# A change to a kernel

A Trainium2 kernel in Tile. Each change is traced through the code before it is run; then its result is given, and at the end why.

## The inputs

From the reference program:

~~~python
D_MODEL = 1024
BATCH = 1
SEQ = 256
DEPTH = 4
CHUNK = 64
N_MIXERS = 3
NORM_EPS = 1e-6
N_SUBLAYER_NORMS = 6
HG_EXPAND = 128
HG_HEADS = D_MODEL // HG_EXPAND
HG_F_DIM = HG_HEADS * HG_EXPAND
HG_V_DIM = D_MODEL // HG_HEADS
HG_BLOCK = 16
HG_MID = HG_BLOCK // 2
DA_HEAD_DIM = 64
DA_HEADS = D_MODEL // (2 * DA_HEAD_DIM)
DA_Q_BLOCK = 128
POOL_WINDOWS = (2, 4, 8, 16)
POOL_GROUPS = len(POOL_WINDOWS)
POOL_GROUP_DIM = D_MODEL // POOL_GROUPS
D_FF = 2816
N_A = (DEPTH + 2) // 3
N_B = (DEPTH + 1) // 3
N_C = DEPTH // 3
kernel_name = "hybrid_hgrn2_diffattn_pool_macaron"
_drawn_inputs = setup_inputs
def setup_inputs(seed: int = 0) -> dict:
    key = jax.random.key(seed)
    ks = jax.random.split(key, 18)
    f32 = jnp.float32
    def dense(k, shape, fan_in):
        return jax.random.normal(k, shape, f32) * fan_in ** -0.5
    def gain(k, shape, s=0.05):
        return 1.0 + s * jax.random.normal(k, shape, f32)
    G, C = POOL_GROUPS, POOL_GROUP_DIM
    return {
        "x": jax.random.normal(ks[0], (BATCH, SEQ, D_MODEL), f32),
        "norm_gains": gain(ks[1], (DEPTH, N_SUBLAYER_NORMS, D_MODEL)),
        "ffn1_w_in": dense(ks[2], (DEPTH, D_MODEL, 2 * D_FF), D_MODEL),
        "ffn1_w_out": dense(ks[3], (DEPTH, D_FF, D_MODEL), D_FF),
        "ffn2_w_in": dense(ks[4], (DEPTH, D_MODEL, 2 * D_FF), D_MODEL),
        "ffn2_w_out": dense(ks[5], (DEPTH, D_FF, D_MODEL), D_FF),
        "hgrn_w_in": dense(ks[6], (N_A, D_MODEL, 2 * HG_F_DIM + 2 * D_MODEL), D_MODEL),
        "hgrn_gnorm": gain(ks[7], (N_A, HG_V_DIM)),
        "hgrn_w_out": dense(ks[8], (N_A, D_MODEL, D_MODEL), D_MODEL),
        "hgrn_lb_raw": 0.5 * jax.random.normal(ks[9], (DEPTH, HG_F_DIM), f32),
        "diff_w_in": dense(ks[10], (N_B, D_MODEL, 3 * D_MODEL), D_MODEL),
        "diff_lambda": 0.1 * jax.random.normal(ks[11], (N_B, 4, DA_HEAD_DIM), f32),
        "diff_subln": gain(ks[12], (N_B, 2 * DA_HEAD_DIM)),
        "diff_w_out": dense(ks[13], (N_B, D_MODEL, D_MODEL), D_MODEL),
        "pool_w_in": dense(ks[14], (N_C, D_MODEL, D_MODEL), D_MODEL),
        "pool_w_group": dense(ks[15], (N_C, G, C, C), C),
        "pool_scale": gain(ks[16], (N_C, D_MODEL), 0.1),
        "pool_w_out": dense(ks[17], (N_C, D_MODEL, D_MODEL), D_MODEL),
    }
def setup_inputs(seed=0):
    import zlib
    import numpy as np
    out = dict(_drawn_inputs(seed))
    spreads = {}
    factors = {}
    for name, (base, spread) in spreads.items():
        noise = np.random.default_rng([zlib.crc32(name.encode()), seed]).standard_normal(out[name].shape)
        drawn = base * np.exp(spread * noise) if base else spread * noise
        out[name] = __import__('jax').numpy.asarray(drawn.astype(out[name].dtype))
    for name, factor in factors.items():
        out[name] = (out[name] * factor).astype(out[name].dtype)
    return out
~~~

## The kernel

This version passes the check below.

~~~python
import math
from contextlib import ExitStack
import numpy as np
import concourse.bass as bass
import concourse.tile as tile
from concourse import mybir
F32 = mybir.dt.float32
F32R = mybir.dt.float32r
BF16 = mybir.dt.bfloat16
U32 = mybir.dt.uint32
AF = mybir.ActivationFunctionType
ALU = mybir.AluOpType
AX = mybir.AxisListType
P = 128
D = 1024
KD = D // P
SEQ = 256
NT = SEQ // P
DEPTH = 4
DFF = 2816
FC = 256
NFC = DFF // FC
EPS = 1e-6
HEADS = 8
HP = HEADS // 2
LEVELS = (16, 32, 64)
WINDOWS = (2, 4, 8, 16)
DA_LAYER = 1
LAM_INIT = 0.8 - 0.6 * math.exp(-0.3 * DA_LAYER)
MASKED = 1e30
PIECES = 10
OUTS = 6
RAWS = 3
LAG = 100
C_IDENT = 0
C_TRI = 128
C_MASK = C_TRI + 768
C_DIST = C_MASK + 256
C_BAND = C_DIST + 384
C_ALL = C_BAND + 12 * 128
def constants():
    c = np.zeros((P, C_ALL), np.float32)
    s = np.arange(P)[:, None]
    t = np.arange(P)[None, :]
    c[:, C_IDENT:C_IDENT + P] = s == t
    same = (s // 16) == (t // 16)
    tri = [same * ((s <= t).astype(np.float32) - (s <= 16 * (t // 16) + 8))]
    for ln in LEVELS:
        mid = (t // (2 * ln)) * 2 * ln + ln
        tri.append(np.where(t >= mid, (s >= mid) & (s <= t), (s > t) & (s < mid)))
    tri += [s > t, s <= t]
    c[:, C_TRI:C_TRI + 768] = np.concatenate(tri, 1)
    one = same & (s <= t)
    masks = [one]
    for ln in LEVELS[:2]:
        left = np.concatenate([(s >= g) & (s < g + ln) & np.ones((1, ln), bool)
                               for g in range(0, P, 2 * ln)], 1)
        masks.append(left)
    c[:, C_MASK:C_MASK + 256] = np.concatenate(masks, 1)
    for tile_, col, n in ((0, 0, P), (1, P, 2 * P)):
        q = tile_ * P + np.arange(P)[:, None]
        k = np.arange(n)[None, :]
        dist = np.abs(q - k).astype(np.float32)
        c[:, C_DIST + col:C_DIST + col + n] = np.where(k // 64 <= q // 64, dist, MASKED)
    for g, w in enumerate(WINDOWS):
        for b, (qs, ks) in enumerate(((0, 0), (P, P), (P, 0))):
            tq = qs + t
            sk = ks + s
            cnt = np.minimum(tq + 1, w).astype(np.float32)
            band = ((sk <= tq) & (sk > tq - w)) / cnt - (sk == tq)
            col = C_BAND + (g * 3 + b) * P
            c[:, col:col + P] = band
    return c
def grouped(w, cols):
    out = []
    for runs in cols:
        a = np.concatenate([w[..., a:b] for a, b in runs], -1)
        a = a.reshape(w.shape[:-2] + (2, 4, P, 512))
        out.append(np.moveaxis(a, -2, -3))
    a = np.stack(out, -5)
    return np.ascontiguousarray(a.reshape(a.shape[:-2] + (2048,)))
def paired(w):
    a = w.reshape(w.shape[:-2] + (w.shape[-2] // 256, 2, P, D))
    a = np.moveaxis(a, -2, -3)
    return np.ascontiguousarray(a.reshape(a.shape[:-2] + (2 * D,)))
FFN_COLS = [((c * FC, c * FC + FC), (DFF + c * FC, DFF + c * FC + FC)) for c in range(NFC)]
HG_COLS = []
for _p in range(HP):
    for _a, _b in ((1, 3), (0, 2)):
        HG_COLS.append(((_a * D + _p * 256, _a * D + _p * 256 + 256),
                        (_b * D + _p * 256, _b * D + _p * 256 + 256)))
DA_COLS = [((p * 256, p * 256 + 256), (D + p * 256, D + p * 256 + 256)) for p in range(HP)]
DA_COLS.insert(0, ((2 * D, 2 * D + 512),))
DA_COLS.append(((2 * D + 512, 3 * D),))
POOL_COLS = [((0, 512),), ((512, 1024),)]
class Trunk:
    def __init__(self, ctx, tc, a, out, plan):
        self.ctx, self.tc, self.nc, self.a, self.out = ctx, tc, tc.nc, a, out
        self.plan = plan
        pool = lambda name, bufs=1, **kw: ctx.enter_context(tc.tile_pool(name=name, bufs=bufs, **kw))
        psum = bass.MemoryType.PSUM
        self.fix = pool("fix")
        self.raw = pool("raw", RAWS)
        self.wp = pool("wp", PIECES)
        self.xp = pool("xp", 2)
        self.hp = pool("hp", 16)
        self.gp = pool("gp", 1)
        self.nm = pool("nm", 1)
        self.sm = pool("sm", 4)
        self.accp = pool("accp", 2, space=psum)
        self.s1p = pool("s1p", 2, space=psum)
        self.trp = pool("trp", 2, space=psum)
        self.pending, self.block, self.turns = [], 0, []
        self.units, self.loaded, self.ready, self.live, self.place = [], [], [], {"in": 0, "out": 0}, None
    def room(self, kind):
        if kind == "in":
            return self.live["in"] + 2 <= PIECES
        return kind == self.place and self.live["out"] + 2 <= OUTS
    def fetch(self, parts=1):
        src, kind, gain = self.units.pop(0)
        r = self.raw.tile([P, 2048], F32, name="raw")
        for n in range(parts):
            s = slice(n * 2048 // parts, (n + 1) * 2048 // parts)
            self.nc.sync.dma_start(r[:, s], src[:, s])
        self.loaded.append((r, kind, gain))
    def pump(self):
        nc = self.nc
        while True:
            did = False
            while self.units and len(self.loaded) < RAWS:
                self.fetch()
                did = True
            if self.loaded and self.room(self.loaded[0][1]):
                r, kind, gain = self.loaded.pop(0)
                pool, bufs = (self.wp, PIECES) if kind == "in" else (self.mx, OUTS)
                unit = []
                low = self.tc.high_priority(offset=-LAG)
                low.__enter__()
                for j in range(2):
                    wh = pool.tile([P, 1024], F32R, name="wh", bufs=bufs)
                    wl = pool.tile([P, 1024], F32R, name="wl", bufs=bufs)
                    x = r[:, j * 1024:(j + 1) * 1024]
                    if gain is None:
                        nc.scalar.copy(wh, x)
                        nc.vector.tensor_sub(wl, x, wh.bitcast(F32))
                    else:
                        for k in range(2):
                            s, g = slice(k * 512, k * 512 + 512), self.gains[:, gain + 2 * j + k:gain + 2 * j + k + 1]
                            nc.scalar.activation(wh[:, s], x[:, s], AF.Copy, scale=g)
                            nc.vector.scalar_tensor_tensor(wl[:, s], x[:, s], g, wh[:, s].bitcast(F32),
                                                           op0=ALU.mult, op1=ALU.subtract)
                    unit.append((wh, wl))
                low.__exit__(None, None, None)
                self.ready.append((unit, kind))
                self.live["in" if kind == "in" else "out"] += 2
                did = True
            if not did:
                return
    def take(self, n):
        while len(self.ready) < n:
            k = len(self.ready)
            self.pump()
            assert len(self.ready) > k, "weight buffers"
        got, self.ready = self.ready[:n], self.ready[n:]
        return [u for u, _ in got]
    def free(self, n, kind="in"):
        self.live[kind] -= 2 * n
        self.pump()
    def in_units(self, w, i, j, n):
        g = (i * 3 + j // 2) * KD
        return [[(w[c, 0], "in", g), (w[c, 1], "in", g + 4)] for c in range(n)]
    def passes(self, out, left, lc, right, rc, start, stop):
        (ah, al), (bh, bl) = left, right
        trio = ((ah, bh), (ah, bl), (al, bh))
        for i, (x, y) in enumerate(trio):
            self.nc.tensor.matmul(out, lhsT=x[:, lc], rhs=y[:, rc],
                                  start=start and i == 0, stop=stop and i == 2)
    def project(self, t, units):
        ps = self.s1p.tile([P, 512], F32, name="s1")
        pieces = [p for u in units for p in u]
        for k in range(KD):
            self.passes(ps, self.xT[t], slice(k * P, (k + 1) * P), pieces[k // 2],
                        slice((k % 2) * 512, (k % 2) * 512 + 512), k == 0, k == KD - 1)
        return ps
    def emit_out(self, acc, hT, unit, first, last, js=range(2)):
        if last:
            for n in range(2):
                for j in range(2):
                    self.passes(acc[:, n * 512:(n + 1) * 512], hT, slice(j * P, (j + 1) * P), unit[j],
                                slice(n * 512, (n + 1) * 512), False, j == 1)
            return
        for j in js:
            for a, b in ((0, 0), (0, 1), (1, 0)):
                for n in range(2):
                    s = slice(n * 512, (n + 1) * 512)
                    self.nc.tensor.matmul(acc[:, s], lhsT=hT[a][:, j * P:(j + 1) * P], rhs=unit[j][b][:, s],
                                          start=first and j + a + b == 0, stop=False)
    def transposed(self, srcs):
        ps = self.trp.tile([P, 512], F32, name="tr")
        for j, s in enumerate(srcs):
            self.nc.tensor.transpose(ps[:, j * P:(j + 1) * P], s, self.ident)
        return ps
    def split_T(self, src):
        nc = self.nc
        ps = self.transposed([src[:, :P], src[:, P:]])
        hh = self.hp.tile([P, 256], F32R, name="hT")
        hl = self.hp.tile([P, 256], F32R, name="hT")
        nc.scalar.copy(hh, ps[:, :256])
        nc.vector.tensor_sub(hl, ps[:, :256], hh.bitcast(F32))
        return hh, hl
    def rsqrt(self, ss, n, post=1.0):
        nc, sm = self.nc, self.sm
        x, o = sm.tile([P, 2], F32, name="rx"), sm.tile([P, 2], F32, name="ro")
        w = ss[0].shape[1]
        x, o, scale = x[:, :w], o[:, :w], 1.0 / (post * post)
        if len(ss) > 1:
            nc.gpsimd.tensor_add(x, ss[0], ss[1])
            ss = [x]
        nc.gpsimd.tensor_scalar(x, ss[0], scale / n, scale * EPS, op0=ALU.mult, op1=ALU.add)
        nc.gpsimd.tensor_tensor(o, x, self.power[:, :w], op=ALU.pow)
        return o
    def pre(self, t):
        nc = self.nc
        xh = self.xp.tile([P, D], F32R, name="xTh")
        xl = self.xp.tile([P, D], F32R, name="xTl")
        for n in range(2):
            s = slice(n * 512, (n + 1) * 512)
            ps = self.transposed([self.h[t][:, n * 512 + j * P:n * 512 + (j + 1) * P] for j in range(4)])
            with self.tc.high_priority():
                nc.scalar.copy(xh[:, s], ps)
                nc.vector.tensor_sub(xl[:, s], ps, xh[:, s].bitcast(F32))
        self.xT[t] = (xh, xl)
    def factors(self, t):
        junk = self.nm.tile([P, D], BF16, name="junk")
        ss = self.sm.tile([P, 1], F32, name="ss")
        self.nc.scalar.activation(junk, self.h[t], AF.Square, accum_out=ss)
        self.rs[t] = self.rsqrt([ss], D)
    def residual(self, t, acc, gpost, last, half):
        nc = self.nc
        with self.tc.high_priority():
            junk = self.nm.tile([P, D], BF16, name="junk")
            tt = self.nm.tile([P, D], F32, name="tt")
            ss = self.sm.tile([P, 2], F32, name="ss2")
            for n in range(2):
                a = slice(n * 512, n * 512 + 512)
                nc.scalar.activation(junk[:, a], acc[:, a], AF.Square, accum_out=ss[:, n:n + 1])
                nc.vector.tensor_mul(tt[:, a], acc[:, a], gpost[:, a])
            r = self.rsqrt([ss[:, 0:1], ss[:, 1:2]], D, half)
            h = self.h[t]
            for n in range(4):
                s = slice(n * 256, (n + 1) * 256)
                nc.vector.scalar_tensor_tensor(h[:, s], tt[:, s], r, h[:, s], op0=ALU.mult, op1=ALU.add)
                if last:
                    (nc.sync, nc.scalar)[n % 2].dma_start(self.out[0, t * P:(t + 1) * P, s], h[:, s])
        if not last:
            self.turns.append(t)
    def turn(self):
        while self.turns:
            t = self.turns.pop(0)
            self.pre(t)
            self.factors(t)
    def run(self):
        nc, a = self.nc, self.a
        for kind, i, j in self.plan:
            self.units += getattr(self, kind + "_units")(i, j)
        self.h, self.xT, self.rs = [], [None] * NT, [None] * NT
        self.ident = self.fix.tile([P, P], F32, name="ident")
        nc.scalar.dma_start(self.ident, a["consts"][:, C_IDENT:C_IDENT + P])
        self.gains = self.fix.tile([P, DEPTH * 3 * KD], F32, name="gains")
        nc.scalar.dma_start(self.gains, a["pre_gains"])
        self.power = self.fix.tile([P, 2], F32, name="power")
        nc.gpsimd.memset(self.power, -0.5)
        for t in range(NT):
            h = self.fix.tile([P, D], F32, name=f"h{t}")
            for n in range(2):
                s = slice(n * 512, (n + 1) * 512)
                nc.sync.dma_start(h[:, s], a["x"][0, t * P:(t + 1) * P, s])
            self.h.append(h)
            if t == 0:
                self.fetch(2)
                self.fetch(2)
        self.pre(0)
        self.factors(0)
        self.pump()
        self.pre(1)
        self.factors(1)
        if any(k == "hgrn" and i > 0 for k, i, j in self.plan):
            self.lower_bound()
        for n, (kind, i, j) in enumerate(self.plan):
            gpost = self.gp.tile([P, D], F32, name="gpost")
            nc.sync.dma_start(gpost, a["post_gains"][i, j // 2].partition_broadcast(P))
            half = 1.0 if j == 2 else 0.5
            self.close = lambda t, acc: self.residual(t, acc, gpost, n + 1 == len(self.plan), half)
            with self.tc.tile_pool(name=kind, bufs=1) as self.mx:
                getattr(self, kind)(i, j)
    def ffn_units(self, i, j):
        w = "ffn1" if j == 0 else "ffn2"
        a, b = self.a[w + "_w_in"][i], self.a[w + "_w_out"][i]
        ins = self.in_units(a, i, j, NFC)
        u = []
        for c in range(NFC + 1):
            if c < NFC:
                u += ins[c]
            if c:
                u.append((b[c - 1], (i, j), None))
        return u
    def glu(self, t, ps):
        nc = self.nc
        sig = self.mx.tile([P, FC], F32, name="sig")
        hh = self.mx.tile([P, FC], F32, name="hh", bufs=2)
        r = self.rs[t]
        nc.scalar.activation(sig, ps[:, :FC], AF.Sigmoid, scale=r)
        nc.vector.scalar_tensor_tensor(sig, ps[:, :FC], r, sig, op0=ALU.mult, op1=ALU.mult)
        nc.vector.scalar_tensor_tensor(hh, ps[:, FC:], r, sig, op0=ALU.mult, op1=ALU.mult)
        return hh
    def ffn(self, i, j):
        self.place = (i, j)
        acc, left = [None, None], {}
        hT, win, wout = {}, {}, {}
        def used(key, kind):
            left[key] = left.get(key, 0) + 1
            if left[key] == NT:
                self.free(1 if kind == "out" else 2, kind)
        def first(c, t):
            if c not in win:
                win[c] = self.take(2)
                if c:
                    wout[c - 1], = self.take(1)
            ps = self.project(t, win[c])
            used(("in", c), "in")
            g = self.glu(t, ps)
            self.turn()
            return g
        def second(c, t, js=range(2)):
            if c == 0:
                acc[t] = self.accp.tile([P, D], F32, name="acc")
            if c not in wout:
                wout[c], = self.take(1)
            self.emit_out(acc[t], hT[c, t], wout[c], c == 0, c == NFC - 1, js)
            if 1 in js:
                used(("out", c), "out")
        e = NFC - 1
        todo = "p00 p10 t00 p01 t10 p11 t01 s00 t11 s01"
        for c in range(2, e):
            todo += f" p{c}0 p{c}1 t{c}0"
            todo += f" s{c - 1}0 s{c - 1}1 t{c}1" if c < e - 1 else f" t{c}1"
        for t in range(NT):
            todo += f" p{e}{t} s{e - 2}{t} a{e - 1}{t} t{e}{t} b{e - 1}{t} s{e}{t} c0{t}"
        g = {}
        for step in todo.split():
            what, c, t = step[0], int(step[1:-1]), int(step[-1])
            if what == "p":
                g[c, t] = first(c, t)
            elif what == "t":
                hT[c, t] = self.split_T(g.pop((c, t)))
            elif what in "sab":
                second(c, t, {"s": (0, 1), "a": (0,), "b": (1,)}[what])
            else:
                self.close(t, acc[t])
        self.place = None
    def later(self, key, stage, lag=1):
        self.pending.append((key, self.block + lag, stage))
    def tick(self):
        self.block += 1
        due = sorted((x for x in self.pending if x[1] <= self.block), key=lambda x: x[0])
        self.pending = [x for x in self.pending if x[1] > self.block]
        for key, _, stage in due:
            after, lag = stage() or (None, 0)
            if after is not None:
                self.later(key, after, lag)
    def mix_out(self, oT):
        units = self.take(4)
        for t in range(NT):
            acc = self.accp.tile([P, D], F32, name="acc")
            for p in range(4):
                while (p, t) not in oT:
                    self.tick()
                self.emit_out(acc, oT[p, t], units[p], p == 0, p == 3)
                if t == NT - 1:
                    self.free(1)
                elif p < 3:
                    self.tick()
                if p == 1:
                    self.turn()
            self.close(t, acc)
            self.tick()
    def head_norm(self, o, gate):
        nc = self.nc
        junk = self.nm.tile([P, D], BF16, name="junk")
        ss = self.sm.tile([P, 2], F32, name="hss")
        for h in range(2):
            s = slice(h * P, (h + 1) * P)
            nc.scalar.activation(junk[:, s], o[:, s], AF.Square, accum_out=ss[:, h:h + 1])
        r = self.rsqrt([ss], P)
        on = self.mx.tile([P, 256], F32, name="on")
        for h in range(2):
            s = slice(h * P, (h + 1) * P)
            nc.vector.scalar_tensor_tensor(on[:, s], o[:, s], r[:, h:h + 1], gate[:, s],
                                           op0=ALU.mult, op1=ALU.mult)
        return on
    def hgrn_units(self, i, j):
        a, b = self.a["hgrn_w_in"][i // 3], self.a["hgrn_w_out"][i // 3]
        u = sum(self.in_units(a, i, j, 2 * HP), [])
        return u + [(b[p], "in", None) for p in range(4)]
    def lower_bound(self):
        nc = self.nc
        dram = self.ctx.enter_context(self.tc.tile_pool(name="dram", bufs=1, space=bass.MemoryType.DRAM))
        self.lbs = dram.tile([2, D], F32, name="lbs")
        raw = self.fix.tile([P, DEPTH, 8], F32, name="lbraw")
        nc.sync.dma_start(raw, self.a["hgrn_lb_raw"].rearrange("l (p j) -> p l j", j=8))
        m = self.fix.tile([P, 8], F32, name="lbm")
        nc.vector.tensor_max(m, raw[:, 0], raw[:, 1])
        nc.vector.tensor_max(m, m, raw[:, 2])
        nc.vector.tensor_max(m, m, raw[:, 3])
        for l in range(DEPTH):
            nc.vector.tensor_sub(raw[:, l], raw[:, l], m)
        nc.scalar.activation(raw, raw, AF.Exp)
        up = self.fix.tile([P, 8], F32, name="lbup")
        nc.vector.tensor_add(up, raw[:, 1], raw[:, 2])
        nc.vector.tensor_add(up, up, raw[:, 3])
        nc.vector.tensor_add(m, up, raw[:, 0])
        nc.vector.reciprocal(m, m)
        lb = self.fix.tile([P, 2, 8], F32, name="lb2")
        nc.vector.tensor_mul(lb[:, 0], up, m)
        nc.vector.tensor_scalar(lb[:, 1], lb[:, 0], -1.0, 1.0, op0=ALU.mult, op1=ALU.add)
        nc.sync.dma_start(self.lbs.rearrange("l (p j) -> p l j", j=8), lb)
    def hgrn(self, i, j):
        nc, mx = self.nc, self.mx
        raw = mx.tile([P, 1280], F32, name="e", bufs=2)[:, :768]
        nc.sync.dma_start(raw, self.a["consts"][:, C_TRI:C_TRI + 768])
        self.tri = mx.tile([P, 768], F32R, name="tri")
        nc.vector.tensor_copy(self.tri, raw)
        mraw = self.nm.tile([P, D], F32, name="tt")[:, :256]
        nc.sync.dma_start(mraw, self.a["consts"][:, C_MASK:C_MASK + 256])
        self.mask = mx.tile([P, 256], U32, name="mask")
        nc.vector.tensor_copy(self.mask, mraw)
        self.gn = mx.tile([P, P], F32, name="gn")
        nc.sync.dma_start(self.gn, self.a["hgrn_gnorm"][i // 3].partition_broadcast(P))
        oT, st = {}, {}
        lbs, units = {}, {}
        def block(c, p, t):
            if (c, p) not in units:
                units[c, p] = self.take(2)
                if c == "a":
                    lbs[p] = None
                    if i:
                        lbs[p] = mx.tile([P, 2, 256], F32, name="lb")
                        nc.sync.dma_start(lbs[p], self.lbs[:, p * 256:(p + 1) * 256].partition_broadcast(P))
            ps = self.project(t, units[c, p])
            if t == NT - 1:
                self.free(2)
            self.tick()
            if c == "a":
                self.hg_gates(p, t, ps, st, lbs[p])
                for b in (t,) if p == 0 else range(NT) if t else ():
                    self.hg_logs(p, b, st)
                    self.later(2 * p + b, lambda b=b: self.hg_decays(p, b, st), 1 if p == 0 else 1 + b)
            else:
                self.hg_keys(p, t, ps, st)
                self.later(2 * p + t, lambda: self.hg_products(p, t, st, oT))
            self.turn()
        for p in range(HP):
            for c, t in (("a", 0), ("b", 0), ("a", 1), ("b", 1)) if p == 0 else (("a", 0), ("a", 1), ("b", 0), ("b", 1)):
                block(c, p, t)
        self.mix_out(oT)
    def hg_gates(self, p, t, ps, st, lb):
        nc, mx, r = self.nc, self.mx, self.rs[t]
        new = lambda name, w=256, dt=F32, bufs=2: mx.tile([P, w], dt, name=name, bufs=bufs)
        kg = new("kg", 512, bufs=3)
        nc.scalar.activation(kg, ps, AF.Sigmoid, scale=r)
        k, gate = kg[:, :256], kg[:, 256:]
        if lb is not None:
            nc.vector.tensor_mul(k, k, lb[:, 1])
            nc.vector.tensor_add(k, k, lb[:, 0])
        nc.vector.scalar_tensor_tensor(gate, ps[:, 256:], r, gate, op0=ALU.mult, op1=ALU.mult)
        gate2 = gate.rearrange("p (h v) -> p h v", h=2)
        nc.vector.tensor_mul(gate2, gate2, self.gn.unsqueeze(1).broadcast_to([P, 2, P]))
        st[p, t] = dict(gate=gate, k=k)
    def hg_logs(self, p, t, st):
        nc, mx = self.nc, self.mx
        k = st[p, t]["k"]
        new = lambda name, dt=F32, bufs=2: mx.tile([P, 256], dt, name=name, bufs=bufs)
        lf = new("lf", bufs=1)
        nc.scalar.activation(lf, k, AF.Ln)
        nc.vector.tensor_scalar(k, k, -1.0, 1.0, op0=ALU.mult, op1=ALU.add)
        lh, ll = new("lh", dt=F32R), new("ll", dt=F32R)
        nc.scalar.copy(lh, lf)
        nc.vector.tensor_sub(ll, lf, lh.bitcast(F32))
        st[p, t]["lf"] = lh, ll
    def hg_decays(self, p, t, st):
        nc, mx = self.nc, self.mx
        s = st[p, t]
        e = mx.tile([P, 1280], F32, name="e", bufs=2).rearrange("p (h c) -> p h c", h=2)
        en = mx.tile([P, 2, P], F32, name="en", bufs=2)
        for h in range(2):
            cs = self.accp.tile([P, D], F32, name="acc")
            for n, part in enumerate(s["lf"]):
                lhs = part[:, h * P:(h + 1) * P]
                nc.tensor.matmul(cs[:, :512], lhsT=lhs, rhs=self.tri[:, :512], start=n == 0, stop=n == 1)
                nc.tensor.matmul(cs[:, 512:640], lhsT=lhs, rhs=self.tri[:, 512 + t * P:640 + t * P],
                                 start=n == 0, stop=n == 1)
            nc.scalar.activation(e[:, h], cs[:, :640], AF.Exp)
            nc.scalar.activation(en[:, h], cs[:, :P], AF.Exp, scale=-1.0)
        s["e"], s["en"] = e, en
    def hg_keys(self, p, t, ps, st):
        nc, mx, r = self.nc, self.mx, self.rs[t]
        s = st[p, t]
        q = mx.tile([P, 256], F32, name="q", bufs=2)
        nc.scalar.activation(q, ps[:, :256], AF.Copy, scale=r)
        v = mx.tile([P, 256], F32, name="v", bufs=4)
        nc.vector.tensor_scalar_mul(v, ps[:, 256:], r)
        s["v"], s["q"] = v, q
    def hg_products(self, p, t, st, oT):
        nc, mx = self.nc, self.mx
        s = st[p, t]
        q, k = s["q"], s["k"]
        tr = self.transposed([q[:, :P], q[:, P:], k[:, :P], k[:, P:]])
        qk = mx.tile([P, 4, P], F32, name="qk", bufs=2)
        nc.scalar.copy(qk, tr.rearrange("p (a b) -> p a b", a=4))
        e, en = s["e"], s["en"]
        qT, kT = qk[:, 0:2], qk[:, 2:4]
        new = lambda name, bufs=1: mx.tile([P, 2, P], F32, name=name, bufs=bufs)
        qr, kr = new("qr"), new("kr")
        nc.vector.tensor_mul(qr, qT, e[:, :, :P])
        nc.vector.tensor_mul(kr, kT, en)
        cross = new("cross", 3)
        nc.vector.tensor_mul(cross, qT if t else kT, e[:, :, 512:640])
        s["cross"] = cross
        mix = []
        for n, ln in enumerate(LEVELS):
            m = new(f"mix{n}")
            cut = lambda a: a.rearrange("p h (s two l) -> p h s two l", two=2, l=ln)
            ev = e[:, :, (n + 1) * P:(n + 2) * P]
            for side, src in ((0, kT), (1, qT)):
                nc.vector.tensor_mul(cut(m)[:, :, :, side], cut(src)[:, :, :, side], cut(ev)[:, :, :, side])
            mix.append(m)
        s["qr"], s["kr"], s["mix"] = qr, kr, mix
        return (lambda: self.hg_scores(p, t, st, oT)), 1
    def hg_scores(self, p, t, st, oT):
        nc, mx = self.nc, self.mx
        s = st[p, t]
        qr, kr, mix, cross = s["qr"], s["kr"], s["mix"], s["cross"]
        new = lambda name: mx.tile([P, 2, P], F32, name=name)
        sc = self.accp.tile([P, D], F32, name="acc")
        for h in range(2):
            nc.tensor.matmul(sc[:, h * P:(h + 1) * P], lhsT=kr[:, h], rhs=qr[:, h], start=True, stop=True)
            if t:
                nc.tensor.matmul(sc[:, 256 + h * P:256 + (h + 1) * P], lhsT=st[p, 0]["cross"][:, h],
                                 rhs=cross[:, h], start=True, stop=True)
            for n, ln in enumerate(LEVELS):
                right = mix[n][:, h].rearrange("p (s two l) -> p s two l", two=2, l=ln)[:, :, 1]
                nc.tensor.matmul(sc[:, 512 + n * P + h * 64:512 + n * P + h * 64 + 64], lhsT=mix[n][:, h],
                                 rhs=right, start=True, stop=True)
        at = new("at")
        nc.gpsimd.memset(at, 0.0)
        nc.vector.copy_predicated(out=at, mask=self.mask[:, :P].unsqueeze(1).broadcast_to([P, 2, P]),
                                  data=sc[:, :256].rearrange("p (h t) -> p h t", h=2))
        for n, ln in enumerate(LEVELS):
            right = at.rearrange("p h (s two l) -> p h s two l", two=2, l=ln)[:, :, :, 1]
            data = sc[:, 512 + n * P:640 + n * P].rearrange("p (h s l) -> p h s l", h=2, l=ln)
            if ln == 64:
                nc.vector.tensor_copy(right[:64], data[:64])
            else:
                m = self.mask[:, P + n * 64:P + n * 64 + 64].rearrange("p (s l) -> p s l", l=ln)
                m = m.unsqueeze(1).broadcast_to([P, 2, 64 // ln, ln])
                nc.vector.copy_predicated(out=right, mask=m, data=data)
        s["at"] = at
        if t:
            s["ax"] = new("ax")
            nc.scalar.copy(s["ax"], sc[:, 256:512].rearrange("p (h t) -> p h t", h=2))
        return (lambda: self.hg_out(p, t, st, oT)), 1
    def hg_out(self, p, t, st, oT):
        nc = self.nc
        s = st[p, t]
        at, ax, v = s["at"], s.get("ax"), s["v"]
        o = self.trp.tile([P, 512], F32, name="tr")
        for h in range(2):
            hs = slice(h * P, (h + 1) * P)
            nc.tensor.matmul(o[:, hs], lhsT=at[:, h], rhs=v[:, hs], start=True, stop=t == 0)
            if t:
                nc.tensor.matmul(o[:, hs], lhsT=ax[:, h], rhs=st[p, 0]["v"][:, hs], start=False, stop=True)
        on = self.head_norm(o, s["gate"])
        def turn():
            oT[p, t] = self.split_T(on)
        return turn, 1
    def diff_units(self, i, j):
        a, b = self.a["diff_w_in"][i // 3], self.a["diff_w_out"][i // 3]
        u = sum(self.in_units(a, i, j, 2 + HP), [])
        return u + [(b[p], "in", None) for p in range(4)]
    def diff(self, i, j):
        nc, mx = self.nc, self.mx
        dist = mx.tile([P, 384], F32, name="dist")
        nc.sync.dma_start(dist, self.a["consts"][:, C_DIST:C_DIST + 384])
        sub = mx.tile([P, P], F32, name="sub")
        nc.sync.dma_start(sub, self.a["diff_subln"][i // 3].partition_broadcast(P))
        sub2 = mx.tile([P, 2, P], F32, name="sub2")
        nc.vector.tensor_scalar_mul(sub2, sub.unsqueeze(1).broadcast_to([P, 2, P]), 1.0 - LAM_INIT)
        lam = mx.tile([P, 2, 2, 64], F32, name="lam")
        nc.sync.dma_start(lam.rearrange("p a b c -> p (a b c)"), self.a["diff_lambda"][i // 3]
                          .rearrange("a b -> (a b)").partition_broadcast(P))
        lp = mx.tile([P, 2, 64], F32, name="lp")
        nc.vector.tensor_mul(lp, lam[:, :, 0], lam[:, :, 1])
        lsum = mx.tile([P, 2], F32, name="lsum")
        nc.vector.tensor_reduce(lsum, lp, axis=AX.X, op=ALU.add)
        nc.scalar.activation(lsum, lsum, AF.Exp)
        nlam = mx.tile([P, 1], F32, name="nlam")
        nc.vector.tensor_sub(nlam, lsum[:, 1:2], lsum[:, 0:1])
        nc.vector.tensor_scalar_add(nlam, nlam, -LAM_INIT)
        v = [mx.tile([P, D], F32, name=f"v{t}") for t in range(NT)]
        oT, st, rs8 = {}, {}, {}
        def values(c, t, ps):
            nc.scalar.activation(v[t][:, c * 512:(c + 1) * 512], ps, AF.Copy, scale=self.rs[t])
        def keys(p, t, ps):
            qk = mx.tile([P, 512], F32, name="qk", bufs=2)
            if t not in rs8:
                rs8[t] = mx.tile([P, 1], F32, name=f"rs8{t}")
                nc.vector.tensor_scalar_mul(rs8[t], self.rs[t], 0.125)
            nc.scalar.activation(qk[:, :256], ps[:, :256], AF.Copy, scale=rs8[t])
            nc.vector.tensor_scalar_mul(qk[:, 256:], ps[:, 256:], self.rs[t])
            self.later(2 * p + t, lambda: turn(p, t, qk))
        def turn(p, t, qk):
            tr = self.transposed([qk[:, n * P:(n + 1) * P] for n in range(4)])
            qT = mx.tile([P, 2, P], F32, name="qT", bufs=3)
            nc.scalar.copy(qT, tr[:, :256].rearrange("p (a b) -> p a b", a=2))
            if t == 0:
                st[p] = mx.tile([P, 2, SEQ], F32, name="kT", bufs=3)
            nc.vector.tensor_copy(st[p][:, :, t * P:(t + 1) * P], tr[:, 256:].rearrange("p (a b) -> p a b", a=2))
            return (lambda: scores(p, t, qT)), 1
        def scores(p, t, qT):
            n = (t + 1) * P
            ws = []
            for h in range(2):
                head = 2 * p + h
                sc = self.accp.tile([P, 2, 512], F32, name="acc")
                for g in range(2):
                    gs = slice(g * 64, g * 64 + 64)
                    nc.tensor.matmul(sc[:, g, :n], lhsT=qT[gs, h], rhs=st[p][gs, h, :n], start=True, stop=True)
                s = mx.tile([P, 2, n], F32, name=f"s{t}", bufs=2)
                d = dist[:, t * P:t * P + n].unsqueeze(1).broadcast_to([P, 2, n])
                nc.vector.scalar_tensor_tensor(s, d, -2.0 ** -(head + 1), sc[:, :, :n], op0=ALU.mult, op1=ALU.add)
                mneg = self.sm.tile([P, 2], F32, name="mneg")
                nc.vector.tensor_reduce(mneg, s, axis=AX.X, op=ALU.max, negate=True)
                sums = self.sm.tile([P, 2], F32, name="sums")
                for g in range(2):
                    nc.scalar.activation(s[:, g], s[:, g], AF.Exp, bias=mneg[:, g:g + 1],
                                         accum_out=sums[:, g:g + 1])
                rec = self.sm.tile([P, 2], F32, name="rec")
                nc.vector.reciprocal(rec, sums)
                nc.vector.tensor_mul(rec[:, 1:2], rec[:, 1:2], nlam)
                w = mx.tile([P, n], F32, name=f"w{t}", bufs=2)
                nc.vector.tensor_scalar_mul(w, s[:, 1], rec[:, 1:2])
                nc.vector.scalar_tensor_tensor(w, s[:, 0], rec[:, 0:1], w, op0=ALU.mult, op1=ALU.add)
                ws.append(w)
            return (lambda: flip(p, t, ws)), 1
        def flip(p, t, ws):
            n = t + 1
            tr = self.transposed([w[:, b * P:(b + 1) * P] for w in ws for b in range(n)])
            wT = mx.tile([P, 2 * n, P], F32, name=f"wT{t}")
            nc.scalar.copy(wT, tr[:, :2 * n * P].rearrange("p (a b) -> p a b", b=P))
            return (lambda: attend(p, t, wT)), 2 if p == 2 else 1
        def attend(p, t, wT):
            o = self.trp.tile([P, 512], F32, name="tr")
            for h in range(2):
                for b in range(t + 1):
                    nc.tensor.matmul(o[:, h * P:(h + 1) * P], lhsT=wT[:, h * (t + 1) + b],
                                     rhs=v[b][:, (2 * p + h) * P:(2 * p + h + 1) * P], start=b == 0, stop=b == t)
            on = self.head_norm(o, sub2.rearrange("p a b -> p (a b)"))
            def last():
                oT[p, t] = self.split_T(on)
            return last, 1
        blocks = "v00 q00 v01 q01 q10 q11 q20 q21 q30 q31 v10 v11"
        units = {}
        for b in blocks.split():
            what, c, t = b[0], int(b[1]), int(b[2])
            if (what, c) not in units:
                units[what, c] = self.take(2)
            ps = self.project(t, units[what, c])
            if t == NT - 1:
                self.free(2)
            if what == "v":
                values(c, t, ps)
            self.tick()
            if what == "q":
                keys(c, t, ps)
            self.turn()
        self.mix_out(oT)
    def pool_units(self, i, j):
        a, b = self.a["pool_w_in"][i // 3], self.a["pool_w_out"][i // 3]
        u = sum(self.in_units(a, i, j, 2), [])
        return u + [(b[p], "in", None) for p in range(4)]
    def pool(self, i, j):
        nc, mx = self.nc, self.mx
        band = mx.tile([P, 4, 3, P], F32, name="band")
        nc.sync.dma_start(band.rearrange("p a b c -> p (a b c)"), self.a["consts"][:, C_BAND:C_ALL])
        wg = mx.tile([P, 4, 2, 256], F32, name="wg")
        nc.sync.dma_start(wg, self.a["pool_w_group"][i // 3])
        psc = mx.tile([P, KD], F32, name="psc")
        nc.sync.dma_start(psc, self.a["pool_scale"][i // 3])
        oT, us = {}, {}
        def spread(c, t):
            tr = self.trp.tile([P, 512], F32, name="tr")
            for b in range(4):
                g, bs = 2 * c + b // 2, slice(b * P, (b + 1) * P)
                nc.tensor.matmul(tr[:, bs], lhsT=us[c, t][:, bs], rhs=band[:, g, t], start=True, stop=t == 0)
                if t:
                    nc.tensor.matmul(tr[:, bs], lhsT=us[c, 0][:, bs], rhs=band[:, g, 2], start=False, stop=True)
            pT = mx.tile([P, 512], F32, name="pT", bufs=2)
            nc.vector.tensor_copy(pT, tr)
            return (lambda: group(c, t, pT)), 1
        def group(c, t, pT):
            y = self.accp.tile([P, D], F32, name="acc")
            for gl in range(2):
                hh = self.hp.tile([P, 256], F32R, name="hT")
                hl = self.hp.tile([P, 256], F32R, name="hT")
                for e in range(2):
                    ys = y[:, (gl * 2 + e) * P:(gl * 2 + e + 1) * P]
                    for b in range(2):
                        nc.tensor.matmul(ys, lhsT=wg[:, 2 * c + gl, b, e * P:(e + 1) * P],
                                         rhs=pT[:, (gl * 2 + b) * P:(gl * 2 + b + 1) * P],
                                         start=b == 0, stop=b == 1)
                    es = slice(e * P, (e + 1) * P)
                    sc = psc[:, (2 * c + gl) * 2 + e:(2 * c + gl) * 2 + e + 1]
                    nc.scalar.activation(hh[:, es], ys, AF.Copy, scale=sc)
                    nc.vector.scalar_tensor_tensor(hl[:, es], ys, sc, hh[:, es].bitcast(F32),
                                                   op0=ALU.mult, op1=ALU.subtract)
                oT[2 * c + gl, t] = (hh, hl)
        units = [self.take(2) for c in range(2)]
        for t in range(NT):
            for c in range(2):
                ps = self.project(t, units[c])
                if t == NT - 1:
                    self.free(2)
                self.tick()
                us[c, t] = mx.tile([P, 512], F32, name="u", bufs=4)
                nc.scalar.activation(us[c, t], ps, AF.Copy, scale=self.rs[t])
                self.later(2 * c + t, lambda c=c, t=t: spread(c, t))
                self.turn()
        self.mix_out(oT)
PLAN = []
for _i in range(DEPTH):
    PLAN += [("ffn", _i, 0), (("hgrn", "diff", "pool")[_i % 3], _i, 2), ("ffn", _i, 4)]
def arrange(inputs):
    a = {k: np.ascontiguousarray(v) for k, v in inputs.items()}
    for w in ("ffn1", "ffn2"):
        a[w + "_w_in"] = grouped(a[w + "_w_in"], FFN_COLS)
        a[w + "_w_out"] = paired(a[w + "_w_out"])
    a["hgrn_w_in"] = grouped(a["hgrn_w_in"], HG_COLS)
    a["diff_w_in"] = grouped(a["diff_w_in"], DA_COLS)
    a["pool_w_in"] = grouped(a["pool_w_in"], POOL_COLS)
    for w in ("hgrn", "diff", "pool"):
        a[w + "_w_out"] = paired(a[w + "_w_out"])
    g = a["pool_w_group"]
    a["pool_w_group"] = np.ascontiguousarray(np.moveaxis(g.reshape(g.shape[0], 4, 2, P, 256), -2, 1))
    a["pool_scale"] = np.ascontiguousarray(np.moveaxis(a["pool_scale"].reshape(-1, KD, P), -1, -2))
    a["consts"] = constants()
    g = a.pop("norm_gains")
    a["pre_gains"] = np.ascontiguousarray(g[:, 0::2].reshape(-1, P).T)
    a["post_gains"] = np.ascontiguousarray(g[:, 1::2])
    return a
def trunk(tc, aps, out, plan=PLAN):
    with ExitStack() as ctx:
        Trunk(ctx, tc, aps, out, plan).run()
def kernel(**inputs):
    import concourse.bacc as bacc
    from concourse.bass_utils import run_bass_kernel_spmd
    a = arrange(inputs)
    nc = bacc.Bacc("TRN2", target_bir_lowering=False, num_devices=1)
    arrays = {f"in_{k}_dram": v for k, v in a.items()}
    aps = {k: nc.dram_tensor(f"in_{k}_dram", v.shape, mybir.dt.from_np(v.dtype), kind="ExternalInput").ap()
           for k, v in a.items()}
    out = nc.dram_tensor("out_0_dram", (1, SEQ, D), F32, kind="ExternalOutput").ap()
    with tile.TileContext(nc) as tc:
        trunk(tc, aps, out)
    r = run_bass_kernel_spmd(nc, [arrays], core_ids=[0])
    return r.results[0]["out_0_dram"]
~~~

## The check

Each version is built for the chip and then run in the instruction-level simulator with its race detector on. The run must end, and the outputs must be finite and agree with the reference within bounds. A version can fail by a data race, a semaphore race, a deadlock, NaN or inf, wrong values, a read of memory that it has not written, or a refusal by the build. The simulator fills memory that was never written with NaN and refuses most reads of bytes that still belong to an earlier tile. Tile gives a tile its slot at its first write; tiles of one tag take their slots in the order in which the code first writes them, while other ready work may be reordered; a deadlock over slots is found when the kernel is built. The race detector takes semaphore waits and drains, with what follows from them, as order. Queue order serves between TensorE's matmuls and transposes, except in the row-tile case below; on another engine it does not order a compute instruction's write after an earlier compute instruction's read, whatever the distance. It also counts as data races, when nothing orders them, two engines on one PSUM bank and 32-partition quadrant, reads included; two matmuls from different row tiles of one tiling mode into one bank and quadrant; and two Pool instructions in which different Q7 cores both read or both write the same 16 partitions, the cores being counted from each operand's start partition. A wait on an engine's compute instruction covers its earlier compute instructions. Most reads of SBUF or PSUM bytes last written under another tensor's name are refused, padding included.

## Change 1, to the kernel above

~~~diff
--- before.py
+++ after.py
@@ -368,30 +368,39 @@
             after, lag = stage() or (None, 0)
             if after is not None:
                 self.later(key, after, lag)
-    def mix_out(self, oT):
-        units = self.take(4)
-        for t in range(NT):
-            acc = self.accp.tile([P, D], F32, name="acc")
-            for p in range(4):
-                while (p, t) not in oT:
-                    self.tick()
-                self.emit_out(acc, oT[p, t], units[p], p == 0, p == 3)
-                if t == NT - 1:
-                    self.free(1)
-                elif p < 3:
-                    self.tick()
-                if p == 1:
-                    self.turn()
-            self.close(t, acc)
+    def mix_out(self, oT, order="00 10 20 30 01 11 21 31"):
+        units, acc = self.take(4), {}
+        order = [(int(x[0]), int(x[1])) for x in order.split()]
+        for n, (p, t) in enumerate(order):
+            if p == 0:
+                acc[t] = self.accp.tile([P, D], F32, name="acc")
+            while (p, t) not in oT:
+                self.tick()
+            self.emit_out(acc[t], oT[p, t], units[p], p == 0, p == 3)
+            if t == NT - 1:
+                self.free(1)
+            if p == 3:
+                self.close(t, acc[t])
             self.tick()
-    def head_norm(self, o, gate):
+            if n and order[n - 1] == (3, 0):
+                self.turn_soon = 1
+            elif getattr(self, "turn_soon", 0):
+                self.turn_soon = 0
+                self.turn()
+    def head_norm(self, o, gate, eps=None):
         nc = self.nc
         junk = self.nm.tile([P, D], BF16, name="junk")
         ss = self.sm.tile([P, 2], F32, name="hss")
         for h in range(2):
             s = slice(h * P, (h + 1) * P)
-            nc.scalar.activation(junk[:, s], o[:, s], AF.Square, accum_out=ss[:, h:h + 1])
-        r = self.rsqrt([ss], P)
+            nc.scalar.activation(junk[:, s], o[:, s], AF.Square, accum_out=ss[:, h:h + 1],
+                                 scale=1.0 if eps is None else P ** -0.5)
+        if eps is None:
+            r = self.rsqrt([ss], P)
+        else:
+            r = self.sm.tile([P, 2], F32, name="ro")
+            nc.gpsimd.tensor_add(ss, ss, eps)
+            nc.gpsimd.tensor_tensor(r, ss, self.power, op=ALU.pow)
         on = self.mx.tile([P, 256], F32, name="on")
         for h in range(2):
             s = slice(h * P, (h + 1) * P)
@@ -628,43 +637,49 @@
             return (lambda: scores(p, t, qT)), 1
         def scores(p, t, qT):
             n = (t + 1) * P
-            ws = []
+            sc = self.accp.tile([P, 2, 512], F32, name="acc")
+            sc = sc[:, :, :2 * n].rearrange("p g (h k) -> p g h k", h=2)
+            s = mx.tile([P, 2, 2, n], F32, name=f"s{t}")
+            mneg, sums = (self.sm.tile([P, 2, 2], F32, name=x) for x in ("mneg", "sums"))
             for h in range(2):
-                head = 2 * p + h
-                sc = self.accp.tile([P, 2, 512], F32, name="acc")
                 for g in range(2):
                     gs = slice(g * 64, g * 64 + 64)
-                    nc.tensor.matmul(sc[:, g, :n], lhsT=qT[gs, h], rhs=st[p][gs, h, :n], start=True, stop=True)
-                s = mx.tile([P, 2, n], F32, name=f"s{t}", bufs=2)
+                    nc.tensor.matmul(sc[:, g, h], lhsT=qT[gs, h], rhs=st[p][gs, h, :n], start=True, stop=True)
+            for h in range(2):
                 d = dist[:, t * P:t * P + n].unsqueeze(1).broadcast_to([P, 2, n])
-                nc.vector.scalar_tensor_tensor(s, d, -2.0 ** -(head + 1), sc[:, :, :n], op0=ALU.mult, op1=ALU.add)
-                mneg = self.sm.tile([P, 2], F32, name="mneg")
-                nc.vector.tensor_reduce(mneg, s, axis=AX.X, op=ALU.max, negate=True)
-                sums = self.sm.tile([P, 2], F32, name="sums")
+                nc.vector.scalar_tensor_tensor(s[:, h], d, -2.0 ** -(2 * p + h + 1), sc[:, :, h],
+                                               op0=ALU.mult, op1=ALU.add)
+                nc.vector.tensor_reduce(mneg[:, h], s[:, h], axis=AX.X, op=ALU.max, negate=True)
                 for g in range(2):
-                    nc.scalar.activation(s[:, g], s[:, g], AF.Exp, bias=mneg[:, g:g + 1],
-                                         accum_out=sums[:, g:g + 1])
-                rec = self.sm.tile([P, 2], F32, name="rec")
-                nc.vector.reciprocal(rec, sums)
-                nc.vector.tensor_mul(rec[:, 1:2], rec[:, 1:2], nlam)
-                w = mx.tile([P, n], F32, name=f"w{t}", bufs=2)
-                nc.vector.tensor_scalar_mul(w, s[:, 1], rec[:, 1:2])
-                nc.vector.scalar_tensor_tensor(w, s[:, 0], rec[:, 0:1], w, op0=ALU.mult, op1=ALU.add)
-                ws.append(w)
-            return (lambda: flip(p, t, ws)), 1
-        def flip(p, t, ws):
+                    nc.scalar.activation(s[:, h, g], s[:, h, g], AF.Exp, bias=mneg[:, h, g:g + 1],
+                                         accum_out=sums[:, h, g:g + 1])
+            def weigh():
+                rec, over, eps = (self.sm.tile([P, 2], F32, name=x) for x in ("rec", "over", "eps"))
+                nc.vector.reciprocal(rec, sums[:, :, 1])
+                nc.vector.scalar_tensor_tensor(over, sums[:, :, 0], nlam, rec, op0=ALU.mult, op1=ALU.mult)
+                ws = []
+                for h in range(2):
+                    w = mx.tile([P, n], F32, name=f"w{t}", bufs=2)
+                    nc.vector.scalar_tensor_tensor(w, s[:, h, 1], over[:, h:h + 1], s[:, h, 0],
+                                                   op0=ALU.mult, op1=ALU.add)
+                    ws.append(w)
+                nc.vector.scalar_tensor_tensor(eps, sums[:, :, 0], EPS, sums[:, :, 0], op0=ALU.mult, op1=ALU.mult)
+                return ws, eps
+            ws, eps = weigh()
+            return (lambda: flip(p, t, ws, eps)), 1
+        def flip(p, t, ws, eps):
             n = t + 1
             tr = self.transposed([w[:, b * P:(b + 1) * P] for w in ws for b in range(n)])
             wT = mx.tile([P, 2 * n, P], F32, name=f"wT{t}")
             nc.scalar.copy(wT, tr[:, :2 * n * P].rearrange("p (a b) -> p a b", b=P))
-            return (lambda: attend(p, t, wT)), 2 if p == 2 else 1
-        def attend(p, t, wT):
+            return (lambda: attend(p, t, wT, eps)), 2 if p == 2 else 1
+        def attend(p, t, wT, eps):
             o = self.trp.tile([P, 512], F32, name="tr")
             for h in range(2):
                 for b in range(t + 1):
                     nc.tensor.matmul(o[:, h * P:(h + 1) * P], lhsT=wT[:, h * (t + 1) + b],
                                      rhs=v[b][:, (2 * p + h) * P:(2 * p + h + 1) * P], start=b == 0, stop=b == t)
-            on = self.head_norm(o, sub2.rearrange("p a b -> p (a b)"))
+            on = self.head_norm(o, sub2.rearrange("p a b -> p (a b)"), eps)
             def last():
                 oT[p, t] = self.split_T(on)
             return last, 1
@@ -683,7 +698,7 @@
             if what == "q":
                 keys(c, t, ps)
             self.turn()
-        self.mix_out(oT)
+        self.mix_out(oT, "00 10 20 01 30 11 21 31")
     def pool_units(self, i, j):
         a, b = self.a["pool_w_in"][i // 3], self.a["pool_w_out"][i // 3]
         u = sum(self.in_units(a, i, j, 2), [])
~~~

### Trace

1. Hunks in order.
- `mix_out`: flattened into an `order` list of (p, t); one `acc[t]` of tag "acc" (pool `accp`, 2 slots of 2 banks) per t; `tick()` after every entry; `turn()` driven by `turn_soon`.
- `head_norm`: optional `eps`; Square with scale `P ** -0.5`; two GpSimd instructions on `ss`, `eps`, `power`, output tag "ro".
- `scores`: one "acc" tile per call, viewed [P, g, h, n]; `s{t}` becomes [P,2,2,n] with 1 buffer; `mneg`, `sums` become [P,2,2]; new tags "over", "eps" in `sm` (4 slots); `w` is left unnormalised.
- `flip`, `attend`: pass `eps` along.
- `diff`: calls `mix_out` with "00 10 20 01 30 11 21 31".

2. Arithmetic. `over` = S0·nlam/S1, so w = s1·over + s0 = S0·(old w), and o = S0·o_old. The sum of squares with scale P^-0.5 is S0²·mean(o_old²). `eps` = S0·EPS·S0. Then r = 1/(S0·sqrt(mean+EPS)), and o·r equals the old product. S0 lies between 1 and 256, so everything stays finite.

3. PSUM layout in `scores`. `sc[:, :, :2 * n]` with n = 128 or 256 fits 512 columns. Index g selects the bank, h the columns h·n..(h+1)·n. The row tile follows `gs`: g=0 uses partitions 0-63 and always writes bank 0, g=1 uses 64-127 and always writes bank 1. Do two row tiles meet in one bank? Not inside the call: a bank sees two matmuls of the same row tile. The Trainium skill, "PSUM — Partial Sum Buffer", states that a first matmul clears written-bits, not data; with `start=True, stop=True` the h=0 result survives the h=1 matmul. The only readers of `sc` are the two VectorE `scalar_tensor_tensor`, with one PSUM input each and `d` in SBUF. Only written columns are read.

4. Operands. `sums[:, h, g:g + 1]` is written for all four (h, g) before `sums[:, :, 1]` and `sums[:, :, 0]` are read; these are step-2 free-dimension views in SBUF. The GpSimd instructions touch only SBUF [P,2] tiles starting at partition 0, so each core keeps its own 16 partitions. `eps` is written in `weigh` before `attend` reads it.

5. Schedule of `diff`. `tick` number k runs in block k; `keys(p,t)` after tick k schedules `turn` at k+1, `scores` k+2, `flip` k+3, `attend` k+4 (k+5 for p=2), `last` one later.
- q00 (k=2): S4 F5 A6 L7
- q01 (k=4): S6 F7 A8 L9
- q10 (5): S7 F8 A9 L10
- q11 (6): S8 F9 A10 L11
- q20 (7): S9 F10 A12 L13
- q21 (8): S10 F11 A13 L14
- q30 (9): S11 F12 A13 L14
- q31 (10): S12 F13 A14 L15

Within a tick the order is by key 2p+t. `values(1,0)` is issued before tick 11 and `values(1,1)` before tick 12, ahead of A20 at 12; the diff leaves this alone.

6. Tag "eps", 4 slots, live from S to A. Writes: 00@4, 01@6, 10@7, 11@8, 20@9, 21@10, 30@11, 31@12. The fifth (20@9) needs one release: A00@6 is earlier. The sixth (21@10) needs two: A01@8. The seventh (30@11) needs three: A10@9. The eighth (31@12) needs four: A11@10. Every release precedes the write in code order, so no cycle arises here.

7. Tag `s{t}`, now 1 buffer. All readers (`weigh`) are issued in the same `scores` call, since `ws, eps = weigh()` runs at once. The next write simply waits for them. `w{t}` still takes 2 slots per call; S10@7 follows F00@5, S20@9 follows F10@8, S11@8 follows F01@7, S31@12 follows F21@11. All closed by code order.

8. Tag "acc" in `diff`'s `mix_out`, entered at block 12, after the last `scores` (S31@12). No later stage allocates "acc": `flip`, `attend` and `split_T` use "tr". Entries: 00 (acc[0] written), tick 13 runs L20, A21, A30, F31; 10, tick 14 runs L21, L30, A31; 20, tick 15 runs L31; 01 writes acc[1], the second slot; then 30, 11, 21, 31 all find `oT` filled. Two live tiles fit two slots. Each acc has its own banks, so interleaving the groups clears no foreign bits; p ascends for each t, with `first` at p=0 and `last` at p=3.

9. `turn_soon` in `diff`. `close(0)` at n=4 appends t=0. At n=5, `order[4] == (3, 0)` sets the flag; n=6 clears it and calls `turn()`. `pre(0)` overwrites `xT[0]` and `factors(0)` overwrites `rs[0]` after all projections. `close(1)` at n=7 leaves t=1 in `turns`; the next `ffn` starts with p00, whose `first` ends in `self.turn()`, before p01. In the default order: close at n=3, flag at n=4, turn at n=5, flag clear on exit. `free(1)` runs four times, once per t=1 entry, after both uses of `units[p]`: t=0 precedes t=1 for each p.

10. Does the new ticking harm `hgrn`, whose `hg_scores` allocates "acc" inside `mix_out`? Blocks number 16. For p=3: b0 at tick 15 schedules products30@16, scores30@17, out30@18, turn@19; b1 at tick 16 schedules products31@17, scores31@18, out31@19, turn@20. Decays of p=3 fall at 15 and 16. New order: emit 00 (acc[0] held), tick 17; emit 10, tick 18; emit 20, tick 19; emit 30, close, tick 20; emit 01 allocates acc[1]. The old code ticked after p=0,1,2 and after `close`, giving the same ticks 17-20. The scores tiles at 17 and 18 rotate through the one free slot, each released by copies issued in the same stage, and acc[1] comes after `close(0)`. The extra ticks for t=1 find `pending` empty.

11. `pool`. Four blocks; spread is scheduled one tick after its block, group one tick later: group(0,0)@3, (1,0)@4, (0,1)@5, (1,1)@6. In `mix_out` acc[0] is held from emit 00; group(0,1)@5 and group(1,1)@6 use the other slot in turn, as with the old tick pattern. acc[1] follows `close(0)`.

12. Tag "hT", 16 slots: eight (p,t) pairs of two tiles fill exactly 16, so holding them longer cannot block. Tags "ro" and "hss": each is consumed within its `head_norm` call. `rs[t]` also carries tag "ro" and must live until `values(1,1)` before tick 12, while `head_norm` allocates "ro" from tick 6. Two slots are held by `rs[0]`, `rs[1]`; the other two rotate, and the old `rsqrt` allocated one "ro" per call at the same points, so the count is unchanged.

13. Space. `s{t}` has 4n floats in one buffer against 2n in two: equal. "over" and "eps" add a few small slots. PSUM use is unchanged.

14. Weighing. No fault was followed to a failure. The riskiest new access is the four score matmuls sharing one tile from two row tiles, closed by `sc[:, g, h]` tying bank to g together with `gs`. The next risk is two live accumulators in `diff`, closed by S31 falling at tick 12, before `mix_out`. The version is expected to pass.

Verdict before the run: it passes the check (chance of passing: 85 in 100).

### Result

The version passed the check. It also gave the right result on a Trainium2 chip.

## Why change 1 passed

A near version failed with a data race:

~~~text
PsumBankConflict: PSUM bank conflict (core 0): PE WRITE(acc_6780) and the earlier PE WRITE(acc_6780) both use PSUM bank 2, partitions 0-31, and nothing orders them: the earlier instruction is PE instruction #3377 and engine PE is only synchronized with PE instructions through #3352. PSUM collision: two Tensor Engine matmuls from different row tiles (stationary operands at SBUF partitions 0 and 64, tiling mode 64x128) write the same PSUM bank quadrant (partitions 0-127 and 0-127) without ordering. The PE array runs different row tiles of one tiling mode concurrently; on trn2 this is NRT error 1004 (PSUM_COLLISION) at 4 or more fp32 columns per matmul and silently wrong sums at 1-2 columns.
[cut]
~~~

From that version to this one:

~~~diff
--- before.py
+++ after.py
@@ -638,5 +638,6 @@
         def scores(p, t, qT):
             n = (t + 1) * P
-            sc = self.accp.tile([P, D], F32, name="acc")[:, :4 * n].rearrange("p (h g k) -> p h g k", h=2, g=2)
+            sc = self.accp.tile([P, 2, 512], F32, name="acc")
+            sc = sc[:, :, :2 * n].rearrange("p g (h k) -> p g h k", h=2)
             s = mx.tile([P, 2, 2, n], F32, name=f"s{t}")
             mneg, sums = (self.sm.tile([P, 2, 2], F32, name=x) for x in ("mneg", "sums"))
@@ -644,8 +645,8 @@
                 for g in range(2):
                     gs = slice(g * 64, g * 64 + 64)
-                    nc.tensor.matmul(sc[:, h, g], lhsT=qT[gs, h], rhs=st[p][gs, h, :n], start=True, stop=True)
+                    nc.tensor.matmul(sc[:, g, h], lhsT=qT[gs, h], rhs=st[p][gs, h, :n], start=True, stop=True)
             for h in range(2):
                 d = dist[:, t * P:t * P + n].unsqueeze(1).broadcast_to([P, 2, n])
-                nc.vector.scalar_tensor_tensor(s[:, h], d, -2.0 ** -(2 * p + h + 1), sc[:, h],
+                nc.vector.scalar_tensor_tensor(s[:, h], d, -2.0 ** -(2 * p + h + 1), sc[:, :, h],
                                                op0=ALU.mult, op1=ALU.add)
                 nc.vector.tensor_reduce(mneg[:, h], s[:, h], axis=AX.X, op=ALU.max, negate=True)
~~~

The riskiest place is `scores`, where four matmuls now share one "acc" tile. `gs = slice(g * 64, g * 64 + 64)` puts the stationary operand at partition 0 or 64, two row tiles. The rule comes from the Trainium skill, "PSUM — Partial Sum Buffer": different row tiles may not access one bank at the same time, and software must order them. The message states the same rule.

`self.accp.tile([P, 2, 512], F32, name="acc")` with `sc[:, g, h]` keeps it: g steps 512 fp32 columns, one bank, and each h stays inside it, ending at column (h+1)·n, at most 2·256 = 512. Each bank receives one row tile per call. The earlier kernel was protected the same way by `sc[:, g, :n]`.

The near version used `"p (h g k) -> p h g k"` with `sc[:, h, g]`, offset (2h+g)·n. For n = 128 all four outputs fill columns 0-511, one bank; for n = 256 the bank follows h. Either way g = 0 and g = 1 write one bank with only queue order between them. That matches the message: two PE writes to `acc_6780`, bank 2, stationary operands at partitions 0 and 64, which are the g = 0 and g = 1 matmuls, since only `scores` slices `lhsT` by `gs`. The near version on a chip: not run; the message gives error 1004 at 4 or more columns.

The trace in hindsight. Step 3 decided it: bank tied to g by `sc[:, g, h]`, row tile tied to g by `gs`; the near version had the same `gs` but another tile view and output index. A recount of the ticks in steps 5, 6, 8, 10 and 11 agrees with the code. The passing build settles the slot questions of steps 6, 8, 10, 11 and 12, where a cycle would have been refused.

To carry over. When matmuls with 64-partition stationary slices are merged into one PSUM tile, compute each output's column offset for every n and check that the index choosing the row tile also chooses the 512-column bank.
